# A change to a kernel

A Trainium2 kernel in Tile. Each change is traced through the code before it is run; then its result is given, and at the end why.

## The inputs

From the reference program:

~~~python
D_MODEL = 1024
BATCH = 1
SEQ = 512
DEPTH = 1
DEC_BATCH = 8
DEC_SEQ = 4
PAST_LEN = 4096
PAGE_SIZE = 128
LRU_WIDTH = D_MODEL // 2
LRU_HEADS = 8
LRU_HEAD_DIM = LRU_WIDTH // LRU_HEADS
LRU_CONV = 4
LRU_C = 8.0
SC_WIDTH = D_MODEL // 2
SC_CONV = 3
SSM_WIDTH = D_MODEL // 2
SSM_GROUP = 16
SSM_GROUPS = SSM_WIDTH // SSM_GROUP
SSM_STATE = 64
N_BRANCH = 3
D_FF = 4 * D_MODEL
N_IN = 2 * LRU_WIDTH + 3 * SC_WIDTH + SSM_WIDTH + N_BRANCH * D_MODEL
SPLITS = [LRU_WIDTH, 2 * LRU_WIDTH, 2 * LRU_WIDTH + SC_WIDTH, 2 * LRU_WIDTH + 2 * SC_WIDTH,
          2 * LRU_WIDTH + 3 * SC_WIDTH, 2 * LRU_WIDTH + 3 * SC_WIDTH + SSM_WIDTH]
ALPHA = (2 * DEPTH) ** 0.25
BETA = (8 * DEPTH) ** -0.25
LN_EPS = 1e-5
kernel_name = "hybrid_rglru_shortconv_s5_step"
F32 = jnp.float32
_first_inputs = setup_inputs
_narrow_inputs = setup_inputs
~~~

## The kernel

This version passes the check below. Parts that the changes do not touch are left out, as marked.

~~~python
import math
from contextlib import ExitStack
import numpy as np
import concourse.bass as bass
import concourse.tile as tile
from concourse import mybir
from concourse._compat import with_exitstack
from concourse.masks import make_identity
F32 = mybir.dt.float32
F32R = mybir.dt.float32r
I32 = mybir.dt.int32
AF = mybir.ActivationFunctionType
ALU = mybir.AluOpType
MUL, ADD, SUB = ALU.mult, ALU.add, ALU.subtract
D = 1024
NB, NS = 8, 4
TS = NB * NS
TP = 512
T = TS + TP
H2 = T // 2
HA = TS + TP // 2
HB = TP // 2
KT = D // 128
NCH = T // 4
ALPHA = 2.0 ** 0.25
EPS = 1e-5
MAGIC = 12582912.0
DFF = 4096
NG = DFF // 512
RAHEAD = 2
W2 = 1
AH1 = 4
UA = [13, 15, 17, 19, 21, 22, 24, 25]
UB = [a + 1 for a in UA]
UC = [a + (2 if a > 18 else 3) for a in UA]
UP = [max(a - 3, UB[i - 2] if i > 1 else 0) for i, a in enumerate(UA)]
K4_FIRST = {"a": (3,), "c": ()}
CP = {}
_o = 0
for _n, _w in (("caw", 16), ("cab", 4), ("gxb", 4), ("gab", 4), ("lam", 4), ("cbw", 12), ("glb", 4),
               ("l1g", 8), ("l1b", 8), ("slc", 96), ("slh", 32), ("ssc", 64),
               ("are", 16), ("aim", 16), ("ldt", 16), ("d", 16), ("h0r", 128), ("h0i", 128)):
    CP[_n] = (_o, _w)
    _o += _w
NCP = _o
ST = {"lc": 0, "lh": 108, "sc": 144, "sr": 216, "si": 360}
NST = 504
def z_blocks():
    us = [20, 21, 22, 23]
    xy = [b for c in range(4) for b in (c, 4 + c)]
    sb = [8, 9, 10, 11]
    cs = [b for c in range(4) for b in (12 + c, 16 + c)]
    return us, xy, sb, cs
@with_exitstack
def kernel_body(ctx: ExitStack, tc: tile.TileContext, I, O):
    nc = tc.nc
    V, S, G, PE = nc.vector, nc.scalar, nc.gpsimd, nc.tensor
    const = ctx.enter_context(tc.tile_pool(name="const", bufs=1))
    slot = ctx.enter_context(tc.tile_pool(name="slot", bufs=14))
    rawp = ctx.enter_context(tc.tile_pool(name="rawp", bufs=3))
    wp = ctx.enter_context(tc.tile_pool(name="wp", bufs=4))
    tp_ = ctx.enter_context(tc.tile_pool(name="tmp", bufs=4))
    small = ctx.enter_context(tc.tile_pool(name="small", bufs=6))
    psb = ctx.enter_context(tc.tile_pool(name="psb", bufs=4, space=bass.MemoryType.PSUM))
    ph1 = ExitStack()
    s1 = ph1.enter_context(tc.tile_pool(name="s1", bufs=1))
    s2 = ph1.enter_context(tc.tile_pool(name="s2", bufs=2))
    def stile(dt=F32, shape=(128, 4, T), name="s"):
        return slot.tile(list(shape), dt, tag="s", name=name)
    def ttile(n=T, name="t"):
        return tp_.tile([128, n], F32, tag="t", name=name)
    def big():
        return psb.tile([128, 2, 512], F32, tag="big", name="big")
    def flat(ps):
        return ps[:, :, 0:H2]
    def two(ap):
        return ap.rearrange("p (h n) -> p h n", h=2)
    NSUB = I["w"].shape[0]
    wst = {"raw": 0, "sub": 0, "r": {}, "hl": {}, "wp2": None, "cnt": -1, "ahead": 2, "lim": 38}
    def w_load(i):
        r = rawp.tile([128, 1024], F32, tag="raw", name="raw")
        nc.sync.dma_start(out=r, in_=I["w"][i])
        wst["r"][i] = r
    def w_raw(i):
        while wst["raw"] <= min(i + RAHEAD, NSUB - 1):
            w_load(wst["raw"])
            wst["raw"] += 1
    def w_split(i, pool=None):
        w_raw(i)
        r = wst["r"].pop(i)
        h, l = wtile(pool)
        S.copy(h, r)
        V.tensor_tensor(l, r, h.bitcast(F32), op=SUB)
        wst["hl"][i] = (h, l)
    def wtile(pool=None):
        if pool is None:
            pool = wp
            if wst["wp2"] is not None:
                wst["cnt"] += 1
                if wst["cnt"] % (4 + W2) >= 4:
                    pool = wst["wp2"]
        h = pool.tile([128, 1024], F32R, tag="wh", name="wh")
        l = pool.tile([128, 1024], F32R, tag="wl", name="wl")
        return h, l
    def wget(i, ahead=None):
        ahead = wst["ahead"] if ahead is None else ahead
        while wst["sub"] <= min(i + ahead, wst["lim"] - 1):
            w_split(wst["sub"])
            wst["sub"] += 1
        return wst["hl"].pop(i)
    cur = [0]
    def wnext(ahead=None):
        r = wget(cur[0], ahead)
        cur[0] += 1
        return r
    def mm3(pairs, first, last, wh, wl, xh, xl):
        for oi, (w, x) in enumerate(((wh, xh), (wh, xl), (wl, xh))):
            for out, a, b in pairs:
                PE.matmul(out, w, x[:, a:b], start=first and oi == 0, stop=last and oi == 2)
    HALVES = ((0, H2), (H2, T))
    PHALVES = ((0, HA), (HA, T))
    def outs_flat(ps):
        return [(ps[:, h, 0:H2], h * H2, (h + 1) * H2) for h in range(2)]
    def outs_p(ps):
        return [(ps[:, 0, 0:HA], 0, HA), (ps[:, 1, TS:HA], HA, T)]
    warm = const.tile([128, 1], F32, name="warm")
# ... lines 127 to 131 left out
    cp = const.tile([128, NCP], F32, name="cp")
    gw = const.tile([128, 2, 4, 128], F32, name="gw")
    def C(n, a=0, b=None):
        o, w = CP[n]
        return cp[:, o + a:o + (w if b is None else b)]
    st = const.tile([128, NST], F32, name="st")
    st_lc = st[:, 0:108].rearrange("p (c b k) -> p c b k", c=4, b=9)
    st_lh = st[:, 108:144].rearrange("p (c b) -> p c b", c=4)
    st_sc = st[:, 144:216].rearrange("p (c b k) -> p c b k", c=4, b=9)
    st_sr = st[:, 216:360].rearrange("p (j b) -> p j b", j=16)
    st_si = st[:, 360:504].rearrange("p (j b) -> p j b", j=16)
    UW = 384
    wu = {}
    for q in range(4):
        r = rawp.tile([128, 1024], F32, tag="raw", name="raw")
# ... lines 147 to 153 left out
        h = wp.tile([128, 1024], F32R, tag="wh", name="wh")
        l = wp.tile([128, 1024], F32R, tag="wl", name="wl")
# ... lines 156 to 167 left out
    ident = const.tile([128, 128], F32, name="ident")
    make_identity(nc, ident)
    def X(k):
        return xh[k // 4][:, k % 4], xl[k // 4][:, k % 4]
    U = stile(shape=(128, 16, NCH), name="U")
    us_t = stile(shape=(128, 4, 4, NCH), name="us_t")
    def us_evac(ct, ps):
        for h in range(2):
            src = ps[:, h, 0:H2].rearrange("p (n s) -> p s n", s=4)
            dst = us_t[:, ct, :, h * (NCH // 2):(h + 1) * (NCH // 2)]
            (S.copy if h else V.tensor_copy)(dst, src)
    ups = [big() for _ in range(3)]
    for q in range(4):
        h, l = wu[q]
# ... lines 182 to 187 left out
    for ct in range(3):
        us_evac(ct, ups[ct])
    def tt(e, o, a, b, op):
        e.tensor_tensor(o, a, b, op=op)
    def ts(e, o, a, s0, s1_, op0, op1=None):
        if op1 is None:
            e.tensor_scalar(o, a, s0, None, op0=op0)
        else:
            e.tensor_scalar(o, a, s0, s1_, op0=op0, op1=op1)
    def ptile(n, name, dt=F32):
        return const.tile([128, n], dt, name=name)
    scr = {"o": 0}
    def stemp(n):
        o = scr["o"]
        scr["o"] += n
        return scr["t"][:, o:o + n]
    def precise_exp(dst, v, n, name):
        k = stemp(n)
        r = stemp(n)
# ... lines 207 to 219 left out
    P = {}
    def params():
# ... lines 222 to 230 left out
        sp = stemp(4)
# ... lines 232 to 241 left out
        V.scalar_tensor_tensor(sp, sp, 2.0, sq, op0=MUL, op1=ADD)
# ... lines 243 to 267 left out
        for c in (c1, c2v, c3):
            V.scalar_tensor_tensor(angf, kk, -c, angf, op0=MUL, op1=ADD)
        r2 = stemp(128)
        sn = const.tile([128, 8, 16], F32, name="sn")
        cn = const.tile([128, 8, 16], F32, name="cn")
        snf = sn.rearrange("p f j -> p (f j)")
        cnf = cn.rearrange("p f j -> p (f j)")
        tt(V, r2, angf, angf, MUL)
        f = [1.0 / math.factorial(i) for i in range(13)]
        ts(V, snf, r2, f[9], -f[7], MUL, ADD)
        for c in (f[5], -f[3], 1.0):
            tt(V, snf, snf, r2, MUL)
            ts(V, snf, snf, c, None, ADD)
        tt(V, snf, snf, angf, MUL)
        ts(V, cnf, r2, -f[10], f[8], MUL, ADD)
        for c in (-f[6], f[4], -f[2], 1.0):
            tt(V, cnf, cnf, r2, MUL)
# ... lines 285 to 301 left out
        A_r = const.tile([128, 16, 4], F32, name="A_r")
        A_i = const.tile([128, 16, 4], F32, name="A_i")
        F_r = const.tile([128, 16, 4], F32, name="F_r")
        F_i = const.tile([128, 16, 4], F32, name="F_i")
        u1, u2 = stemp(16), stemp(16)
        def cmul(orr, oi, ar, ai, br, bi):
            tt(V, u1, ar, br, MUL)
            tt(V, u2, ai, bi, MUL)
            tt(V, orr, u1, u2, SUB)
            tt(V, u1, ar, bi, MUL)
            tt(V, u2, ai, br, MUL)
            tt(V, oi, u1, u2, ADD)
# ... lines 314 to 338 left out
        P.update(A_r=A_r, A_i=A_i, F_r=F_r, F_i=F_i, rho=rho, cn=cn, sn=sn)
    def etable():
        E_r = stile(shape=(128, 16, 128), name="E_r")
        E_i = stile(shape=(128, 16, 128), name="E_i")
        cn, sn = P["cn"], P["sn"]
        G.memset(E_r[:, :, 0:1], 1.0)
        G.memset(E_i[:, :, 0:1], 0.0)
        et = stile(shape=(128, 2, 16, 64), name="Et")
        t1, t2 = et[:, 0], et[:, 1]
        for m in range(7):
            n = 1 << m
            cb = cn[:, m + 1].unsqueeze(2).to_broadcast([128, 16, n])
            sb_ = sn[:, m + 1].unsqueeze(2).to_broadcast([128, 16, n])
            er, ei = E_r[:, :, 0:n], E_i[:, :, 0:n]
            a, b = t1[:, :, 0:n], t2[:, :, 0:n]
            tt(G, a, er, cb, MUL)
            tt(G, b, ei, sb_, MUL)
            tt(G, E_r[:, :, n:2 * n], a, b, SUB)
            tt(G, a, er, sb_, MUL)
            tt(G, b, ei, cb, MUL)
            tt(G, E_i[:, :, n:2 * n], a, b, ADD)
        P.update(E_r=E_r, E_i=E_i)
    ZC, YT = [], []
    SU = {}
    ssr = const.tile([128, 16, NB], F32, name="ssr")
    ssi = const.tile([128, 16, NB], F32, name="ssi")
    def ssm_pre(u):
        j0 = 2 * u
        bc = s1.tile([128, 2, 4, 32], F32, tag="bc", name="bc", bufs=2)
        nc.sync.dma_start(out=bc, in_=I["bc"][:, j0:j0 + 2])
        wt = s1.tile([128, 2, 2, 4, 32], F32, tag="wt", name="wt")
        oo = s2.tile([128, 2, 2, 4, 32], F32, tag="oo", name="oo")
        t1 = s1.tile([128, 2, 4, 32], F32, tag="xc", name="sp1")
        t2 = s1.tile([128, 2, 4, 32], F32, tag="xd", name="sp2")
        nci = s2.tile([128, 2, 32], F32, tag="nci", name="nci")
        sh = [128, 2, 4, 32]
        def cb(x):
            return x[:, j0:j0 + 2].unsqueeze(3).to_broadcast(sh)
        def bb(i):
            return bc[:, :, i].unsqueeze(2).to_broadcast(sh)
        Fr, Fi, Ar, Ai = cb(P["F_r"]), cb(P["F_i"]), cb(P["A_r"]), cb(P["A_i"])
        ts(G, nci, bc[:, :, 3], -1.0, None, MUL)
        nb = nci.unsqueeze(2).to_broadcast(sh)
        tt(G, t1, Fr, bb(0), MUL)
        tt(G, t2, Fi, bb(1), MUL)
        tt(G, wt[:, 0], t1, t2, SUB)
        tt(G, t1, Fr, bb(1), MUL)
        tt(G, t2, Fi, bb(0), MUL)
        tt(G, wt[:, 1], t1, t2, ADD)
        tt(G, t1, Ar, bb(2), MUL)
        tt(G, t2, Ai, nb, MUL)
        tt(G, oo[:, 0], t1, t2, ADD)
        tt(G, t1, Ar, nb, MUL)
        tt(G, t2, Ai, bb(2), MUL)
        tt(G, oo[:, 1], t1, t2, SUB)
        SU[u] = {"bc": bc, "wt": wt, "oo": oo, "nci": nci}
    def ssm_a(u):
        q = SU[u]
        wt, bc, nci = q["wt"], q["bc"], q["nci"]
        pb = big()
        wps, kps = pb[:, 0], pb[:, 1]
        for r in range(2):
            for j in range(2):
                o = (2 * r + j) * 128
                PE.transpose(wps[:, o:o + 128], wt[:, r, j].rearrange("p s c -> p (s c)"), ident)
        W = s1.tile([128, 2, 2, 128], F32, tag="W", name="W")
        S.copy(W.rearrange("p r j n -> p (r j n)"), wps)
        for j in range(2):
            o = kps[:, 32 * j:32 * j + 32]
            PE.matmul(o, wt[:, 0, j].rearrange("p s c -> p (s c)"), bc[:, j, 2], start=True, stop=False)
            PE.matmul(o, wt[:, 1, j].rearrange("p s c -> p (s c)"), nci[:, j], start=False, stop=True)
        M = s1.tile([128, 2, 128], F32, tag="M", name="M")
        G.memset(M, 0.0)
        n = 0
        for s in range(4):
            for sp in range(s, 4):
                qd = 3 - (sp - s)
                dst = M[32 * s:32 * s + 32, :, 32 * sp:32 * sp + 32]
                src = kps[32 * qd:32 * qd + 32, 0:64].rearrange("p (j c) -> p j c", j=2)
                (S.copy if n % 2 else V.tensor_copy)(dst, src)
                n += 1
        for j in range(2):
            V.scalar_tensor_tensor(M[:, j], ident, C("d", 2 * u + j, 2 * u + j + 1), M[:, j], op0=MUL, op1=ADD)
        q["W"], q["M"] = W, M
    def ssm_b(u):
        q = SU[u]
        W = q["W"]
        j0 = 2 * u
        sps = []
        pb = big()
        for r in range(2):
            b = pb[:, r]
            for j in range(2):
                PE.matmul(b[:, j * NCH:(j + 1) * NCH], W[:, r, j], U[:, j0 + j], start=True, stop=True)
            sps.append(b[:, 0:2 * NCH].rearrange("p (j n) -> p j n", j=2))
        V.tensor_copy(ssr[:, j0:j0 + 2], sps[0][:, :, 0:NB])
        V.tensor_copy(ssi[:, j0:j0 + 2], sps[1][:, :, 0:NB])
        sr, si = sps[0][:, :, NB:], sps[1][:, :, NB:]
        er, ei = P["E_r"][:, j0:j0 + 2], P["E_i"][:, j0:j0 + 2]
        X_ = s1.tile([128, 2, 2, 128], F32, tag="X", name="X")
        a = s1.tile([128, 2, 128], F32, tag="xa", name="xa")
        b = s1.tile([128, 2, 128], F32, tag="xb", name="xb")
        c = s1.tile([128, 2, 128], F32, tag="xc", name="xc")
        d = s1.tile([128, 2, 128], F32, tag="xd", name="xd")
        tt(V, a, sr, er, MUL)
        tt(V, b, si, ei, MUL)
        tt(V, c, si, er, MUL)
        tt(V, d, sr, ei, MUL)
        tt(V, X_[:, 0], a, b, ADD)
        tt(V, X_[:, 1], c, d, SUB)
        for j in range(2):
            rb = P["rho"][:, j0 + j:j0 + j + 1].to_broadcast([128, 128])
            for r in range(2):
                V.tensor_tensor_scan(X_[:, r, j], rb, X_[:, r, j], 0.0, op0=MUL, op1=ADD)
        HP = s2.tile([128, 2, 2, 137], F32, tag="HP", name="HP")
        G.memset(HP[:, :, :, 8:9], 0.0)
        G.tensor_copy(HP[:, 0, :, 0:NB], C("h0r", 8 * j0, 8 * j0 + 16).rearrange("p (j b) -> p j b", j=2))
        G.tensor_copy(HP[:, 1, :, 0:NB], C("h0i", 8 * j0, 8 * j0 + 16).rearrange("p (j b) -> p j b", j=2))
        tt(V, a, er, X_[:, 0], MUL)
        tt(V, b, ei, X_[:, 1], MUL)
        tt(V, c, er, X_[:, 1], MUL)
        tt(V, d, ei, X_[:, 0], MUL)
        tt(G, HP[:, 0, :, 9:137], a, b, SUB)
        tt(G, HP[:, 1, :, 9:137], c, d, ADD)
        S.copy(st_sr[:, j0:j0 + 2, 8:9], HP[:, 0, :, 136:137])
        S.copy(st_si[:, j0:j0 + 2, 8:9], HP[:, 1, :, 136:137])
        q["HP"] = HP
    def ssm_c(u):
        q = SU.pop(u)
        M, oo, HP = q["M"], q["oo"], q["HP"]
        b = big()
        y = b[:, 0, 0:2 * NCH].rearrange("p (j n) -> p j n", j=2)
        for j in range(2):
            PE.matmul(y[:, j], M[:, j], U[:, 2 * u + j], start=True, stop=False)
            PE.matmul(y[:, j], oo[:, 0, j].rearrange("p s c -> p (s c)"), HP[:, 0, j, 0:NCH], start=False, stop=False)
            PE.matmul(y[:, j], oo[:, 1, j].rearrange("p s c -> p (s c)"), HP[:, 1, j, 0:NCH], start=False, stop=True)
        if not YT:
            YT.append(stile(shape=(128, 16, NCH), name="Y"))
        Y = YT[0]
        S.activation(Y[:, 2 * u:2 * u + 2], y, AF.Gelu_apprx_tanh)
    def z_move(jj):
        if not ZC:
            ZC.append(stile(shape=(128, 4, 4, NCH), name="zc"))
        zc = ZC[0]
        for s in range(4):
            nc.sync.dma_start(out=zc[32 * jj:32 * jj + 32, :, s], in_=YT[0][32 * s:32 * s + 32, jj:16:4])
    def ssm_state():
        a4r = P["A_r"][:, :, 3].unsqueeze(2).to_broadcast([128, 16, NB])
        a4i = P["A_i"][:, :, 3].unsqueeze(2).to_broadcast([128, 16, NB])
        h0r = C("h0r").rearrange("p (j b) -> p j b", j=16)
        h0i = C("h0i").rearrange("p (j b) -> p j b", j=16)
        a = s1.tile([128, 16, NB], F32, tag="xa", name="fa")
        b = s1.tile([128, 16, NB], F32, tag="xb", name="fb")
        tt(G, a, a4r, h0r, MUL)
        tt(G, b, a4i, h0i, MUL)
        tt(G, a, a, b, SUB)
        tt(G, st_sr[:, :, 0:NB], a, ssr, ADD)
        tt(G, a, a4r, h0i, MUL)
        tt(G, b, a4i, h0r, MUL)
        tt(G, a, a, b, ADD)
        tt(G, st_si[:, :, 0:NB], a, ssi, ADD)
    def z_tile(outs):
        h, l = wnext()
        for k in range(KT):
            a, b = X(k)
            sl = slice(k * 128, k * 128 + 128)
            mm3(outs, k == 0, k == KT - 1, h[:, sl], l[:, sl], a, b)
# ... lines 506 to 509 left out
    def u_move(jj):
        for sx in range(4):
            nc.sync.dma_start(out=U[32 * sx:32 * sx + 32, jj:16:4], in_=us_t[32 * jj:32 * jj + 32, :, sx])
    SL, SH_, SSC = C("slc"), C("slh"), C("ssc")
    aT = stile(name="aT")
    bx = stile(name="bx")
    gy = stile(name="gy")
    xcs = {}
    def a_conv(ct, ps):
        xp = ttile(571, "xp")
        xs = xp[:, 0:56].rearrange("p (b k) -> p b k", b=NB)
        V.tensor_copy(xs[:, :, 0:3], SL[:, 24 * ct:24 * ct + 24].rearrange("p (b k) -> p b k", b=NB))
        V.memset(xp[:, 56:59], 0.0)
        S.copy(xs[:, :, 3:7], ps[:, 0, 0:TS].rearrange("p (b s) -> p b s", b=NB))
        S.copy(two(xp[:, 59:571]), ps[:, :, TS:HA])
        S.copy(st_lc[:, ct, 0:NB], xs[:, :, 4:7])
        S.copy(st_lc[:, ct, NB], xp[:, 568:571])
        def w(k):
            return C("caw", 4 * k + ct, 4 * k + ct + 1)
        acc = ttile(568, "cacc")
        V.tensor_scalar(acc, xp[:, 0:568], w(0), C("cab", ct, ct + 1), op0=MUL, op1=ADD)
        for k in (1, 2):
            V.scalar_tensor_tensor(acc, xp[:, k:568 + k], w(k), acc, op0=MUL, op1=ADD)
        xc = ttile(T, "xc")
        V.scalar_tensor_tensor(xc[:, 0:TS].rearrange("p (b s) -> p b s", b=NB), xs[:, :, 3:7], w(3),
                               acc[:, 0:56].rearrange("p (b k) -> p b k", b=NB)[:, :, 0:4], op0=MUL, op1=ADD)
        V.scalar_tensor_tensor(xc[:, TS:T], xp[:, 59:571], w(3), acc[:, 56:568], op0=MUL, op1=ADD)
        xcs[ct] = xc
    def a_gate(ct):
        xc = xcs.pop(ct)
        hb, c2 = P["hb"], P["c2"]
        tx = ttile(T, "tx")
        for g in range(2):
# ... lines 543 to 545 left out
            if g == 0:
                S.activation(two(tx), flat(ps), AF.Tanh, bias=hb[:, ct:ct + 1], scale=0.5)
                V.scalar_tensor_tensor(bx[:, ct], tx, 1.0, xc, op0=ADD, op1=MUL)
            else:
                ta = ttile(T, "ta")
                S.activation(two(ta), flat(ps), AF.Tanh, bias=hb[:, 4 + ct:5 + ct], scale=0.5)
                S.activation(aT[:, ct], ta, AF.Tanh, bias=c2[:, ct:ct + 1], scale=c2[:, ct:ct + 1])
    AQ = {}
    def a_sqrt():
        AQ["q"] = stile(name="q")
        S.activation(AQ["q"], aT, AF.Sqrt, scale=-1.0)
    def a_coef(ct):
        r = ttile(T, "r")
        ts(G, r, aT[:, ct], -1.0, 1.0, MUL, ADD)
        V.reciprocal(r, r)
        ts(G, aT[:, ct], r, 2.0, -1.0, MUL, ADD)
        tt(V, r, r, AQ["q"][:, ct], MUL)
        tt(V, bx[:, ct], bx[:, ct], r, MUL)
    def a_scan():
        tm = s1.tile([128, 4, NB], F32, tag="tm", name="tm")
        prev = C("slh").rearrange("p (c b) -> p c b", c=4)
        for s in range(4):
            tt(V, tm, aT[:, :, s:TS:4], prev, MUL)
            prev = bx[:, :, s:TS:4]
            tt(V, prev, tm, prev, ADD)
        S.copy(st_lh[:, :, 0:NB], prev)
        for ct in range(4):
            V.tensor_tensor_scan(bx[:, ct, TS:T], aT[:, ct, TS:T], bx[:, ct, TS:T], 0.0, op0=MUL, op1=ADD)
        S.copy(st_lh[:, :, NB:NB + 1], bx[:, :, T - 1:T])
    def a_out(ct):
        tt(V, gy[:, ct], gy[:, ct], bx[:, ct], MUL)
        if ct == 0:
            AQ["ah"], AQ["al"] = stile(F32R, name="ah"), stile(F32R, name="al")
        S.copy(AQ["ah"][:, ct], gy[:, ct])
        tt(V, AQ["al"][:, ct], gy[:, ct], AQ["ah"][:, ct].bitcast(F32), SUB)
    side = {}
    def at(i, f, *a):
        side.setdefault(i, []).append((f, a))
    def run_side(i):
        for f, a in side.pop(i, []):
            f(*a)
    for u in range(8):
        at(UP[u], ssm_pre, u)
        at(UA[u], ssm_a, u)
        at(UB[u], ssm_b, u)
        at(UC[u], ssm_c, u)
    for jj in range(4):
        at(1 + jj, u_move, jj)
        at(30 + jj, z_move, jj)
    for ct in range(4):
        at(2 * ct + 2, a_gate, ct)
        at(9 + ct, a_coef, ct)
        at(14 + ct, a_out, ct)
    at(2, etable)
    side[9].insert(0, (a_sqrt, ()))
    at(13, a_scan)
    at(UB[7], ssm_state)
    at(UC[7], lambda: x_load())
    ti = 0
    for ct in range(4):
        ps = big()
# ... lines 607 to 613 left out
        run_side(ti)
        ti += 1
    sbt = stile(name="sbt")
    for ct in range(4):
        ps = big()
        z_tile(outs_flat(ps))
        S.copy(two(sbt[:, ct]), flat(ps))
        run_side(ti)
        ti += 1
    bh, bl = stile(F32R, name="bh"), stile(F32R, name="bl")
    for ct in range(4):
        ps = big()
        z_tile(outs_p(ps))
        sc = ttile(T, "sc")
        S.copy(sc[:, 0:TS], ps[:, 0, 0:TS])
        S.copy(two(sc[:, TS:T]), ps[:, :, TS:HA])
        run_side(ti)
        ti += 1
        ps = big()
        z_tile(outs_p(ps))
        up = ttile(562, "up")
        us_ = up[:, 0:48].rearrange("p (b k) -> p b k", b=NB)
        V.tensor_copy(us_[:, :, 0:2], SSC[:, 16 * ct:16 * ct + 16].rearrange("p (b k) -> p b k", b=NB))
        V.memset(up[:, 48:50], 0.0)
        tt(V, us_[:, :, 2:6], ps[:, 0, 0:TS].rearrange("p (b s) -> p b s", b=NB),
           sc[:, 0:TS].rearrange("p (b s) -> p b s", b=NB), MUL)
        tt(V, two(up[:, 50:562]), ps[:, :, TS:HA], two(sc[:, TS:T]), MUL)
        S.copy(st_sc[:, ct, 0:NB], us_[:, :, 4:6])
        S.copy(st_sc[:, ct, NB], up[:, 560:562])
        def w(k):
            return C("cbw", 4 * k + ct, 4 * k + ct + 1)
        acc = ttile(560, "bacc")
        V.tensor_scalar(acc, up[:, 0:560], w(0), None, op0=MUL)
        V.scalar_tensor_tensor(acc, up[:, 1:561], w(1), acc, op0=MUL, op1=ADD)
        vv = ttile(T, "vv")
        V.scalar_tensor_tensor(vv[:, 0:TS].rearrange("p (b s) -> p b s", b=NB), us_[:, :, 2:6], w(2),
                               acc[:, 0:48].rearrange("p (b k) -> p b k", b=NB)[:, :, 0:4], op0=MUL, op1=ADD)
        V.scalar_tensor_tensor(vv[:, TS:T], up[:, 50:562], w(2), acc[:, 48:560], op0=MUL, op1=ADD)
        tt(V, vv, vv, sbt[:, ct], MUL)
        S.copy(bh[:, ct], vv)
        tt(V, bl[:, ct], vv, bh[:, ct].bitcast(F32), SUB)
        run_side(ti)
        ti += 1
    N1, N2 = slice(0, H2), slice(H2, T)
    X0 = [[t[i] for t in (xh, xl)] for i in range(2)]
    xq = []
    def x_load():
        for i in range(2):
            xq.append(stile(name="xq"))
            nc.sync.dma_start(out=xq[i], in_=I["xT"][:, 4 * i:4 * i + 4])
    def t_put(t):
        d = stile(F32R, shape=(128, 2, 4, H2), name="Tt")
        S.copy(d[:, 0], t)
        V.tensor_tensor(d[:, 1], t, d[:, 0].bitcast(F32), op=SUB)
        return d
    def t_sum(i):
        a, b = xq
        d, e = ((a, N1), (a, N2), (b, N2), (b, N1))[i], ((a, N2), (b, N2), (b, N2), (b, N1))[i]
        f = (d, d, (a, N1), (b, N2))[i]
        d, e, f = (x[:, :, n] for x, n in (d, e, f))
        tt(V, d, e, f, SUB)
    def t_puts():
        a, b = xq
        return [t_put(x[:, :, n]) for x, n in ((a, N1), (b, N2), (a, N2), (b, N1))]
    def t_make(x):
        sr = srp.tile([128, 2, 4, H2], F32, tag="sr", name="sr")
        u, v = sr[:, 0], sr[:, 1]
        tt(V, u, x[0][:, :, N2], x[0][:, :, N1], SUB)
        r = [t_put(u)]
        tt(V, v, x[1][:, :, N2], u, SUB)
        r.append(t_put(v))
        tt(V, u, x[1][:, :, N2], x[0][:, :, N2], SUB)
        r.append(t_put(u))
        tt(V, v, x[1][:, :, N1], v, SUB)
        r.append(t_put(v))
        return r
    wq = {"prep": [], "n": 0, "live": 0, "t": [], "cap": 4 + W2, "pool": {}, "free": []}
    def pump():
        while wq["live"] < wq["cap"] and wq["n"] < len(wq["prep"]):
            wq["t"].append(wq["prep"][wq["n"]]())
            wq["n"] += 1
            wq["live"] += 1
        if wq["n"] == len(wq["prep"]):
            while wq["live"] < wq["cap"] and wst["sub"] < wst["lim"]:
                w_split(wst["sub"], wq["free"].pop(0))
                wst["sub"] += 1
                wq["live"] += 1
    def take():
        pump()
        return wq["t"].pop(0)
    def done(W):
        wq["live"] -= 1
        wq["free"].append(wq["pool"].pop(id(W[0])))
        pump()
    def raw(i, j):
        w_raw(j)
        return wst["r"][i]
    def split(src, n=1024):
        pool = wq["free"].pop(0)
        h, l = wtile(pool)
        wq["pool"][id(h)] = pool
        S.copy(h[:, 0:n], src)
        V.tensor_tensor(l[:, 0:n], src, h[:, 0:n].bitcast(F32), op=SUB)
        return h, l
    def ready(i):
        W = wst["hl"].pop(i)
        wq["pool"][id(W[0])] = wq["free"].pop(-1)
        return W
    def add_plain(i):
        wq["prep"].append(lambda: ready(i) if i in wst["hl"] else split(raw(i, i)))
    def add_pair(i):
        sd = {}
        def p_s():
            a, b = raw(i, i), raw(i + 1, i)
            sr = srp.tile([128, 2048], F32, tag="sr", name="sr")
            A11, A12, A21, A22 = a[:, 0:512], a[:, 512:], b[:, 0:512], b[:, 512:]
            S1, S2, S3, S4 = (sr[:, 512 * q:512 * q + 512] for q in range(4))
            tt(G, S1, A21, A22, ADD)
            tt(G, S2, S1, A11, SUB)
            tt(G, S3, A11, A21, SUB)
            tt(G, S4, A12, S2, SUB)
            sd["s"] = sr
            return split(sr[:, 0:1024])
        wq["prep"] += [lambda: split(raw(i, i)), p_s, lambda: split(sd["s"][:, 1024:]),
                       lambda: split(raw(i + 1, i)[:, 512:], 512)]
    def prod(out, W, o, x):
        h, l = W
        for k in range(4):
            sl = slice(o + 128 * k, o + 128 * k + 128)
            for oi, (w, y) in enumerate(((h, x[0]), (h, x[1]), (l, x[0]))):
                PE.matmul(out, w[:, sl], y[:, k], start=k == 0 and oi == 0, stop=k == 3 and oi == 2)
    def pair7(X, Tt):
        t = [ttile(T, "rl") for _ in range(2)]
        uu = upp.tile([128, 4, H2], F32, tag="uu", name="uu")
        p1, u2, u3, u4 = (uu[:, i] for i in range(4))
        def Tx(i):
            return [Tt[i][:, 0], Tt[i][:, 1]]
        def mk():
            return big()[:, 0, 0:H2]
# ... lines 753 to 783 left out
    def k4(ps_outs, W, c, kh, kl):
        h, l = W
        for k in range(4):
            sl = slice(k * 256 + c * 128, k * 256 + c * 128 + 128)
            mm3(ps_outs, k == 0, k == 3, h[:, sl], l[:, sl], kh[:, k], kl[:, k])
    def merge_b(kh, kl):
        nonlocal ti
        W = None
        for mt in range(8):
            g = big()
            z_tile(outs_flat(g))
            if mt % 2 == 0:
                W = wnext()
            p = big()
            k4(outs_flat(p), W, mt % 2, kh, kl)
            th = ttile(T, "th")
            S.activation(two(th), flat(g), AF.Tanh, scale=0.5)
            V.scalar_tensor_tensor(two(M_(mt)), two(th), 1.0, flat(p), op0=ADD, op1=MUL)
            run_side(ti)
            ti += 1
    def merge7(kh, kl, k4f, pl, out=None):
        nonlocal ti
        def prj():
            W = take()
            r = []
            for e in range(2):
                r.append(big())
                k4(outs_flat(r[e]), W, e, kh, kl)
            done(W)
            return r
        for q in range(4):
# ... lines 815 to 817 left out
            elif q in pl:
                ps, t, g = [], [ttile(T, "t") for _ in range(2)], []
                for e in range(2):
                    g.append(big())
                    W = take()
# ... lines 823 to 845 left out
    def M_(mt):
        return m[mt // 4][:, mt % 4]
    merge_b(bh, bl)
    ph1.close()
    srp = ctx.enter_context(tc.tile_pool(name="srp", bufs=1))
    upp = ctx.enter_context(tc.tile_pool(name="upp", bufs=1))
    wst["wp2"] = ctx.enter_context(tc.tile_pool(name="wp2", bufs=W2))
# ... lines 853 to 887 left out
    for ct in range(4):
# ... lines 889 to 891 left out
    W = None
    for ct in range(4):
        if ct % 2 == 0:
            W = take()
# ... lines 896 to 902 left out
        S.activation(two(th), flat(ps), AF.Tanh, bias=P["hb"][:, 8 + ct:9 + ct], scale=0.5)
        V.scalar_tensor_tensor(th, th, 1.0, zt, op0=ADD, op1=MUL)
# ... lines 905 to 907 left out
        V.scalar_tensor_tensor(dv, tv, 0.5, cv.bitcast(F32), op0=MUL, op1=SUB)
# ... lines 909 to 918 left out
    def pair_ap(t, mp, a, b):
        return t[mp // 2][:, 2 * (mp % 2):2 * (mp % 2) + 2, a:b]
    TOK = ((0, 32), (32, 160), (160, 288), (288, 416), (416, 544))
    L = {}
    epst = const.tile([128, 1], F32, name="epst")
    V.memset(epst, EPS)
    l1g = const.tile([128, 8], F32, name="l1g")
    ts(V, l1g, C("l1g"), -0.5, None, MUL)
    def ln_T(t):
        c0, c1 = TOK[t]
        n = c1 - c0
        tp = big()
        for ft in range(8):
            o = 128 * (ft % 4)
            PE.transpose(tp[0:n, ft // 4, o:o + 128], x1[ft // 4][:, ft % 4, c0:c1], ident)
        bs = small.tile([128, 2, 6], F32, tag="bs", name="bs")
        for h in range(2):
            V.bn_stats(bs[0:n, h], tp[0:n, h])
        L[t] = [n, tp, bs]
    def ln_rstd(n, bs):
        mv = small.tile([128, 2], F32, tag="mv", name="mv")
        V.bn_aggr(mv[0:n], bs[0:n])
        rs = small.tile([128, 4], F32, tag="rs", name="rs")
        v, y, q, nm = (rs[0:n, i:i + 1] for i in range(4))
        mu = mv[0:n, 0:1]
        S.activation(y, mv[0:n, 1:2], AF.Sqrt, bias=epst[0:n])
        ts(V, v, mv[0:n, 1:2], EPS, None, ADD)
        V.reciprocal(y, y)
        V.scalar_tensor_tensor(q, y, v, y, op0=MUL, op1=MUL)
        V.scalar_tensor_tensor(y, q, 3.0, y, op0=SUB, op1=MUL)
        return mu, y, nm
    def ln1_N(t):
        n, tp, bs = L[t]
        mu, y, nm = ln_rstd(n, bs)
        V.scalar_tensor_tensor(nm, mu, -1.0, y, op0=MUL, op1=MUL)
        xn = stile(shape=(128, 2, 512), name="xn")
        S.activation(xn[0:n], tp[0:n], AF.Identity, bias=nm, scale=y)
        L[t] = [n, xn]
    def ln1_B(t):
# ... lines 958 to 970 left out
        for a in range(2):
            S.copy(x1h[a][:, :, c0:c1], x1[a][:, :, c0:c1])
            tt(G, x1l[a][:, :, c0:c1], x1[a][:, :, c0:c1], x1h[a][:, :, c0:c1].bitcast(F32), SUB)
    def kmm(outs, W, nk, kw, c, xs, k0, K):
        h, l = W
        for k in range(nk):
            sl = slice(k * kw + c, k * kw + c + 128)
            kk = k0 + k
            mm3(outs, kk == 0, kk == K - 1, h[:, sl], l[:, sl], xs[0][kk // 4][:, kk % 4], xs[1][kk // 4][:, kk % 4])
    def tokmm(out, W, xs, k0, K, c0, first):
        h, l = W
        for k in range(2):
            kk = k0 + k
            xa, xb = (x[kk // 4][:, kk % 4, c0:c0 + 128] for x in xs)
            sl = slice(512 * k, 512 * k + 512)
            for oi, (x, w) in enumerate(((xa, h), (xa, l), (xb, h))):
                PE.matmul(out, x, w[:, sl], start=first and kk == 0 and oi == 0, stop=kk == K - 1 and oi == 2)
    def wo_A():
        for mp in range(4):
            ps = big()
            for e in range(2):
                kmm([(ps[:, e, 0:HA], 0, HA)], wnext(), KT, 128, 0, (mh, ml), 0, KT)
            r = pair_ap(x1, mp, 0, HA)
            V.scalar_tensor_tensor(r, r, ALPHA, ps[:, :, 0:HA], op0=MUL, op1=ADD)
    bsB = [small.tile([128, 2, 6], F32, tag="bs", name="bs") for _ in range(2)]
    wob = {}
    def wo_B(i):
# ... lines 998 to 1000 left out
        W = wnext()
# ... lines 1002 to 1046 left out
    def up_pair(g, q):
        if g not in fs:
            fs[g] = ([stile(F32R, name="fh")], [stile(F32R, name="fl")])
        fh, fl = fs[g][0][0], fs[g][1][0]
        t = pair7(X1, Tt1)
        for e in range(2):
            f, v = 2 * q + e, t[e]
            S.activation(v, v, AF.Relu)
            S.activation(v, v, AF.Square)
            S.copy(fh[:, f], v)
            tt(V, fl[:, f], v, fh[:, f].bitcast(F32), SUB)
    def down_mp(g, mp, W):
        for e in range(2):
            ps = big()
            kmm(outs_flat(ps), W, 4, 256, 128 * e, fs[g], 0, 4)
            dst = two(x1[mp // 2][:, 2 * (mp % 2) + e])
            V.scalar_tensor_tensor(dst, dst, ALPHA if g == 0 else 1.0, flat(ps), op0=MUL, op1=ADD)
# ... lines 1064 to 1072 left out
    for g in range(2, NG):
        for q in range(2):
            for mp in (2 * q, 2 * q + 1):
                W = take()
# ... lines 1077 to 1081 left out
    def downh(Ws, g, a, b, ln=()):
        n = b - a
        for mp in range(4):
            ps = big()
            for e in range(2):
                kmm([(ps[:, e, 0:n], a, b)], Ws[mp], 4, 256, 128 * e, fs[g], 0, 4)
            r = pair_ap(x1, mp, a, b)
            V.tensor_tensor(r, r, ps[:, :, 0:n], op=ADD)
            if mp < len(ln):
                ln_T(ln[mp])
                ln2_N(ln[mp])
# ... lines 1093 to 1112 left out
    def wslot():
        i = cur[0]
        cur[0] += 1
        assert wst["sub"] == i
        w_raw(i)
        wst["sub"] += 1
        r = wst["r"].pop(i)
        t = stile(F32R, shape=(128, 2, 1024), name="w7")
        S.copy(t[:, 0], r)
        V.tensor_tensor(t[:, 1], r, t[:, 0].bitcast(F32), op=SUB)
        return t[:, 0], t[:, 1]
    def toklast(out, c, c0):
        for e in range(2):
            h, l = W7[2 * c + e]
            for k in range(4):
                xa, xb = (x[0][:, k, c0:c0 + 128] for x in fs[g7])
                sl = slice(256 * k, 256 * k + 256)
                for oi, (x, w) in enumerate(((xa, h), (xa, l), (xb, h))):
                    PE.matmul(out[:, 256 * e:256 * e + 256], x, w[:, sl], start=False, stop=e == 1 and k == 3 and oi == 2)
# ... lines 1132 to 1142 left out
    for t in (3, 4):
        c0, c1 = TOK[t]
        ps = [big() for _ in range(2)]
        bs = small.tile([128, 2, 6], F32, tag="bs", name="bs")
# ... lines 1147 to 1153 left out
def _layout(i):
    f = np.float32
    def A(n):
        return np.asarray(i[n], dtype=f)
# ... lines 1158 to 1160 left out
    def k8(w, cols):
        return w[:, cols].reshape(8, 128, -1).transpose(1, 0, 2).reshape(128, -1)
    def blk(w, b):
        return k8(w, slice(128 * b, 128 * b + 128))
    def k4(w, c):
        return w[:, 256 * c:256 * c + 256].reshape(4, 128, 256).transpose(1, 0, 2).reshape(128, 1024)
    us, xy, sb, cs = z_blocks()
# ... lines 1168 to 1170 left out
        subs.append(np.concatenate([u3[q], np.zeros((128, 256), f)], axis=1))
# ... lines 1172 to 1175 left out
    def merge(base, p, k4f=None):
        for q in range(4):
            z = [blk(w_in, base + 2 * q), blk(w_in, base + 2 * q + 1)]
            w4 = [k4(p, q)]
            if k4f is None:
                subs.extend(z[:1] + w4 + z[1:])
            else:
                subs.extend(w4 + z if q in k4f else z + w4)
# ... lines 1184 to 1197 left out
    def ups(g):
        for b in range(4):
            subs.append(blk(mu, 4 * g + b))
    def downs(g):
        for c in range(4):
            subs.append(k4(md[512 * g:512 * g + 512], c))
# ... lines 1204 to 1215 left out
    def fm(v):
        return v.reshape(-1, 128).T
    def gp(v):
        return v.reshape(16, 128).T
    cols = {
# ... lines 1221 to 1229 left out
        "d": np.tile(A("ssm_d")[0].reshape(16, 32).T, (4, 1)),
# ... lines 1231 to 1252 left out
def _unlayout(y, st):
    lc = st[:, 0:108].reshape(128, 4, 9, 3).transpose(2, 3, 1, 0).reshape(9, 3, 512)
    lh = st[:, 108:144].reshape(128, 4, 9).transpose(2, 1, 0).reshape(9, 512)
    sc = st[:, 144:216].reshape(128, 4, 9, 2).transpose(2, 3, 1, 0).reshape(9, 2, 512)
    sr = st[:, 216:360].reshape(128, 16, 9).transpose(2, 1, 0).reshape(9, 32, 64)
    si = st[:, 360:504].reshape(128, 16, 9).transpose(2, 1, 0).reshape(9, 32, 64)
    ys, yp = y[:TS].reshape(NB, NS, D), y[TS:].reshape(1, TP, D)
    states = (lc, lh, sc, sr, si)
    return (yp, ys) + tuple(np.ascontiguousarray(s[8:9][None]) for s in states) + \
        tuple(np.ascontiguousarray(s[0:8][None]) for s in states)
def kernel(**inputs):
# ... lines 1264 to 1268 left out
    I = {k: nc.dram_tensor(f"in_{k}_dram", v.shape, F32, kind="ExternalInput").ap() for k, v in lay.items()}
    O = {
        "y": nc.dram_tensor("out_0_dram", (T, D), F32, kind="ExternalOutput").ap(),
        "st": nc.dram_tensor("out_1_dram", (128, NST), F32, kind="ExternalOutput").ap(),
# ... lines 1273 to 1278 left out
~~~

## The check

Each version is built for the chip and then run in the instruction-level simulator with its race detector on. The run must end, and the outputs must be finite and agree with the reference within bounds. A version can fail by a data race, a semaphore race, a deadlock, NaN or inf, wrong values, a read of memory that it has not written, or a refusal by the build. The simulator fills memory that was never written with NaN and refuses most reads of bytes that still belong to an earlier tile. Tile gives a tile its slot at its first write; tiles of one tag take their slots in the order in which the code first writes them, while other ready work may be reordered; a deadlock over slots is found when the kernel is built. The race detector takes semaphore waits and drains, with what follows from them, as order. Queue order serves between TensorE's matmuls and transposes, except in the row-tile case below; on another engine it does not order a compute instruction's write after an earlier compute instruction's read, whatever the distance. It also counts as data races, when nothing orders them, two engines on one PSUM bank and 32-partition quadrant, reads included; two matmuls from different row tiles of one tiling mode into one bank and quadrant; and two Pool instructions in which different Q7 cores both read or both write the same 16 partitions, the cores being counted from each operand's start partition. A wait on an engine's compute instruction covers its earlier compute instructions. Most reads of SBUF or PSUM bytes last written under another tensor's name are refused, padding included.

## Change 1, to the kernel above

~~~diff
--- before.py
+++ after.py
@@ -30,10 +30,10 @@
 RAHEAD = 2
 W2 = 1
 AH1 = 4
-UA = [13, 15, 17, 19, 21, 22, 24, 25]
+UA = [10, 13, 16, 18, 20, 21, 23, 24]
 UB = [a + 1 for a in UA]
 UC = [a + (2 if a > 18 else 3) for a in UA]
-UP = [max(a - 3, UB[i - 2] if i > 1 else 0) for i, a in enumerate(UA)]
+UP = [max(a - 3, UA[i - 1] if i else 0) for i, a in enumerate(UA)]
 K4_FIRST = {"a": (3,), "c": ()}
 CP = {}
 _o = 0
@@ -175,7 +175,7 @@
         for h in range(2):
             src = ps[:, h, 0:H2].rearrange("p (n s) -> p s n", s=4)
             dst = us_t[:, ct, :, h * (NCH // 2):(h + 1) * (NCH // 2)]
-            (S.copy if h else V.tensor_copy)(dst, src)
+            S.copy(dst, src)
     ups = [big() for _ in range(3)]
     for q in range(4):
         h, l = wu[q]
@@ -268,10 +268,8 @@
         for c in (c1, c2v, c3):
             V.scalar_tensor_tensor(angf, kk, -c, angf, op0=MUL, op1=ADD)
         r2 = stemp(128)
-        sn = const.tile([128, 8, 16], F32, name="sn")
-        cn = const.tile([128, 8, 16], F32, name="cn")
-        snf = sn.rearrange("p f j -> p (f j)")
-        cnf = cn.rearrange("p f j -> p (f j)")
+        snf, cnf = stemp(128), stemp(128)
+        sn, cn = (x.rearrange("p (f j) -> p f j", f=8) for x in (snf, cnf))
         tt(V, r2, angf, angf, MUL)
         f = [1.0 / math.factorial(i) for i in range(13)]
         ts(V, snf, r2, f[9], -f[7], MUL, ADD)
@@ -351,15 +349,19 @@
             sb_ = sn[:, m + 1].unsqueeze(2).to_broadcast([128, 16, n])
             er, ei = E_r[:, :, 0:n], E_i[:, :, 0:n]
             a, b = t1[:, :, 0:n], t2[:, :, 0:n]
-            tt(G, a, er, cb, MUL)
-            tt(G, b, ei, sb_, MUL)
-            tt(G, E_r[:, :, n:2 * n], a, b, SUB)
-            tt(G, a, er, sb_, MUL)
-            tt(G, b, ei, cb, MUL)
-            tt(G, E_i[:, :, n:2 * n], a, b, ADD)
+            e = V if m < 4 else G
+            tt(e, a, er, cb, MUL)
+            tt(e, b, ei, sb_, MUL)
+            tt(e, E_r[:, :, n:2 * n], a, b, SUB)
+            tt(e, a, er, sb_, MUL)
+            tt(e, b, ei, cb, MUL)
+            tt(e, E_i[:, :, n:2 * n], a, b, ADD)
         P.update(E_r=E_r, E_i=E_i)
     ZC, YT = [], []
     SU = {}
+    MM = [s1.tile([128, 2, 128], F32, tag=f"M{i}", name="M") for i in range(2)]
+    for M_z in MM:
+        G.memset(M_z, 0.0)
     ssr = const.tile([128, 16, NB], F32, name="ssr")
     ssi = const.tile([128, 16, NB], F32, name="ssi")
     def ssm_pre(u):
@@ -368,8 +370,7 @@
         nc.sync.dma_start(out=bc, in_=I["bc"][:, j0:j0 + 2])
         wt = s1.tile([128, 2, 2, 4, 32], F32, tag="wt", name="wt")
         oo = s2.tile([128, 2, 2, 4, 32], F32, tag="oo", name="oo")
-        t1 = s1.tile([128, 2, 4, 32], F32, tag="xc", name="sp1")
-        t2 = s1.tile([128, 2, 4, 32], F32, tag="xd", name="sp2")
+        t2 = s1.tile([128, 2, 4, 32], F32, tag="sp", name="sp")
         nci = s2.tile([128, 2, 32], F32, tag="nci", name="nci")
         sh = [128, 2, 4, 32]
         def cb(x):
@@ -379,18 +380,11 @@
         Fr, Fi, Ar, Ai = cb(P["F_r"]), cb(P["F_i"]), cb(P["A_r"]), cb(P["A_i"])
         ts(G, nci, bc[:, :, 3], -1.0, None, MUL)
         nb = nci.unsqueeze(2).to_broadcast(sh)
-        tt(G, t1, Fr, bb(0), MUL)
-        tt(G, t2, Fi, bb(1), MUL)
-        tt(G, wt[:, 0], t1, t2, SUB)
-        tt(G, t1, Fr, bb(1), MUL)
-        tt(G, t2, Fi, bb(0), MUL)
-        tt(G, wt[:, 1], t1, t2, ADD)
-        tt(G, t1, Ar, bb(2), MUL)
-        tt(G, t2, Ai, nb, MUL)
-        tt(G, oo[:, 0], t1, t2, ADD)
-        tt(G, t1, Ar, nb, MUL)
-        tt(G, t2, Ai, bb(2), MUL)
-        tt(G, oo[:, 1], t1, t2, SUB)
+        for d, x, y, p, q, op in ((wt[:, 0], Fr, bb(0), Fi, bb(1), SUB), (wt[:, 1], Fr, bb(1), Fi, bb(0), ADD),
+                                  (oo[:, 0], Ar, bb(2), Ai, nb, ADD), (oo[:, 1], Ar, nb, Ai, bb(2), SUB)):
+            tt(G, d, x, y, MUL)
+            tt(G, t2, p, q, MUL)
+            tt(G, d, d, t2, op)
         SU[u] = {"bc": bc, "wt": wt, "oo": oo, "nci": nci}
     def ssm_a(u):
         q = SU[u]
@@ -401,22 +395,18 @@
             for j in range(2):
                 o = (2 * r + j) * 128
                 PE.transpose(wps[:, o:o + 128], wt[:, r, j].rearrange("p s c -> p (s c)"), ident)
-        W = s1.tile([128, 2, 2, 128], F32, tag="W", name="W")
-        S.copy(W.rearrange("p r j n -> p (r j n)"), wps)
         for j in range(2):
             o = kps[:, 32 * j:32 * j + 32]
             PE.matmul(o, wt[:, 0, j].rearrange("p s c -> p (s c)"), bc[:, j, 2], start=True, stop=False)
             PE.matmul(o, wt[:, 1, j].rearrange("p s c -> p (s c)"), nci[:, j], start=False, stop=True)
-        M = s1.tile([128, 2, 128], F32, tag="M", name="M")
-        G.memset(M, 0.0)
-        n = 0
+        W = s1.tile([128, 2, 2, 128], F32, tag="W", name="W")
+        S.copy(W.rearrange("p r j n -> p (r j n)"), wps)
+        M = MM[u % 2]
         for s in range(4):
             for sp in range(s, 4):
                 qd = 3 - (sp - s)
-                dst = M[32 * s:32 * s + 32, :, 32 * sp:32 * sp + 32]
-                src = kps[32 * qd:32 * qd + 32, 0:64].rearrange("p (j c) -> p j c", j=2)
-                (S.copy if n % 2 else V.tensor_copy)(dst, src)
-                n += 1
+                S.copy(M[32 * s:32 * s + 32, :, 32 * sp:32 * sp + 32],
+                       kps[32 * qd:32 * qd + 32, 0:64].rearrange("p (j c) -> p j c", j=2))
         for j in range(2):
             V.scalar_tensor_tensor(M[:, j], ident, C("d", 2 * u + j, 2 * u + j + 1), M[:, j], op0=MUL, op1=ADD)
         q["W"], q["M"] = W, M
@@ -424,28 +414,19 @@
         q = SU[u]
         W = q["W"]
         j0 = 2 * u
-        sps = []
         pb = big()
         for r in range(2):
-            b = pb[:, r]
             for j in range(2):
-                PE.matmul(b[:, j * NCH:(j + 1) * NCH], W[:, r, j], U[:, j0 + j], start=True, stop=True)
-            sps.append(b[:, 0:2 * NCH].rearrange("p (j n) -> p j n", j=2))
-        V.tensor_copy(ssr[:, j0:j0 + 2], sps[0][:, :, 0:NB])
-        V.tensor_copy(ssi[:, j0:j0 + 2], sps[1][:, :, 0:NB])
-        sr, si = sps[0][:, :, NB:], sps[1][:, :, NB:]
-        er, ei = P["E_r"][:, j0:j0 + 2], P["E_i"][:, j0:j0 + 2]
-        X_ = s1.tile([128, 2, 2, 128], F32, tag="X", name="X")
-        a = s1.tile([128, 2, 128], F32, tag="xa", name="xa")
-        b = s1.tile([128, 2, 128], F32, tag="xb", name="xb")
-        c = s1.tile([128, 2, 128], F32, tag="xc", name="xc")
-        d = s1.tile([128, 2, 128], F32, tag="xd", name="xd")
-        tt(V, a, sr, er, MUL)
-        tt(V, b, si, ei, MUL)
-        tt(V, c, si, er, MUL)
-        tt(V, d, sr, ei, MUL)
-        tt(V, X_[:, 0], a, b, ADD)
-        tt(V, X_[:, 1], c, d, SUB)
+                PE.matmul(pb[:, r, j * NCH:(j + 1) * NCH], W[:, r, j], U[:, j0 + j], start=True, stop=True)
+        sv = pb[:, :, 0:2 * NCH].rearrange("p r (j n) -> p r j n", j=2)
+        S.copy(ssr[:, j0:j0 + 2], sv[:, 0, :, 0:NB])
+        S.copy(ssi[:, j0:j0 + 2], sv[:, 1, :, 0:NB])
+        er, ei = (P[n][:, j0:j0 + 2].unsqueeze(1).to_broadcast([128, 2, 2, 128]) for n in ("E_r", "E_i"))
+        X_, x, y = (s1.tile([128, 2, 2, 128], F32, tag=n, name=n) for n in ("X", "xx", "xy"))
+        tt(V, x, sv[:, :, :, NB:], er, MUL)
+        tt(V, y, sv[:, :, :, NB:], ei, MUL)
+        tt(V, X_[:, 0], x[:, 0], y[:, 1], ADD)
+        tt(V, X_[:, 1], x[:, 1], y[:, 0], SUB)
         for j in range(2):
             rb = P["rho"][:, j0 + j:j0 + j + 1].to_broadcast([128, 128])
             for r in range(2):
@@ -454,19 +435,17 @@
         G.memset(HP[:, :, :, 8:9], 0.0)
         G.tensor_copy(HP[:, 0, :, 0:NB], C("h0r", 8 * j0, 8 * j0 + 16).rearrange("p (j b) -> p j b", j=2))
         G.tensor_copy(HP[:, 1, :, 0:NB], C("h0i", 8 * j0, 8 * j0 + 16).rearrange("p (j b) -> p j b", j=2))
-        tt(V, a, er, X_[:, 0], MUL)
-        tt(V, b, ei, X_[:, 1], MUL)
-        tt(V, c, er, X_[:, 1], MUL)
-        tt(V, d, ei, X_[:, 0], MUL)
-        tt(G, HP[:, 0, :, 9:137], a, b, SUB)
-        tt(G, HP[:, 1, :, 9:137], c, d, ADD)
-        S.copy(st_sr[:, j0:j0 + 2, 8:9], HP[:, 0, :, 136:137])
-        S.copy(st_si[:, j0:j0 + 2, 8:9], HP[:, 1, :, 136:137])
+        tt(V, x, X_, er, MUL)
+        tt(V, y, X_, ei, MUL)
+        tt(G, HP[:, 0, :, 9:137], x[:, 0], y[:, 1], SUB)
+        tt(G, HP[:, 1, :, 9:137], x[:, 1], y[:, 0], ADD)
         q["HP"] = HP
     def ssm_c(u):
         q = SU.pop(u)
         M, oo, HP = q["M"], q["oo"], q["HP"]
         b = big()
+        S.copy(st_sr[:, 2 * u:2 * u + 2, 8:9], HP[:, 0, :, 136:137])
+        S.copy(st_si[:, 2 * u:2 * u + 2, 8:9], HP[:, 1, :, 136:137])
         y = b[:, 0, 0:2 * NCH].rearrange("p (j n) -> p j n", j=2)
         for j in range(2):
             PE.matmul(y[:, j], M[:, j], U[:, 2 * u + j], start=True, stop=False)
@@ -487,8 +466,8 @@
         a4i = P["A_i"][:, :, 3].unsqueeze(2).to_broadcast([128, 16, NB])
         h0r = C("h0r").rearrange("p (j b) -> p j b", j=16)
         h0i = C("h0i").rearrange("p (j b) -> p j b", j=16)
-        a = s1.tile([128, 16, NB], F32, tag="xa", name="fa")
-        b = s1.tile([128, 16, NB], F32, tag="xb", name="fb")
+        a = s1.tile([128, 16, NB], F32, tag="sp", name="fa")
+        b = s1.tile([128, 16, NB], F32, tag="W", name="fb")
         tt(G, a, a4r, h0r, MUL)
         tt(G, b, a4i, h0i, MUL)
         tt(G, a, a, b, SUB)
@@ -518,7 +497,7 @@
     def a_conv(ct, ps):
         xp = ttile(571, "xp")
         xs = xp[:, 0:56].rearrange("p (b k) -> p b k", b=NB)
-        V.tensor_copy(xs[:, :, 0:3], SL[:, 24 * ct:24 * ct + 24].rearrange("p (b k) -> p b k", b=NB))
+        S.copy(xs[:, :, 0:3], SL[:, 24 * ct:24 * ct + 24].rearrange("p (b k) -> p b k", b=NB))
         V.memset(xp[:, 56:59], 0.0)
         S.copy(xs[:, :, 3:7], ps[:, 0, 0:TS].rearrange("p (b s) -> p b s", b=NB))
         S.copy(two(xp[:, 59:571]), ps[:, :, TS:HA])
@@ -527,7 +506,7 @@
         def w(k):
             return C("caw", 4 * k + ct, 4 * k + ct + 1)
         acc = ttile(568, "cacc")
-        V.tensor_scalar(acc, xp[:, 0:568], w(0), C("cab", ct, ct + 1), op0=MUL, op1=ADD)
+        S.activation(acc, xp[:, 0:568], AF.Identity, bias=C("cab", ct, ct + 1), scale=w(0))
         for k in (1, 2):
             V.scalar_tensor_tensor(acc, xp[:, k:568 + k], w(k), acc, op0=MUL, op1=ADD)
         xc = ttile(T, "xc")
@@ -554,13 +533,16 @@
     def a_sqrt():
         AQ["q"] = stile(name="q")
         S.activation(AQ["q"], aT, AF.Sqrt, scale=-1.0)
-    def a_coef(ct):
-        r = ttile(T, "r")
+    def a_rec(ct):
+        if "r" not in AQ:
+            AQ["r"] = stile(name="r")
+        r = AQ["r"][:, ct]
         ts(G, r, aT[:, ct], -1.0, 1.0, MUL, ADD)
         V.reciprocal(r, r)
-        ts(G, aT[:, ct], r, 2.0, -1.0, MUL, ADD)
-        tt(V, r, r, AQ["q"][:, ct], MUL)
         tt(V, bx[:, ct], bx[:, ct], r, MUL)
+    def a_coef(ct):
+        ts(G, aT[:, ct], AQ["r"][:, ct], 2.0, -1.0, MUL, ADD)
+        tt(V, bx[:, ct], bx[:, ct], AQ["q"][:, ct], MUL)
     def a_scan():
         tm = s1.tile([128, 4, NB], F32, tag="tm", name="tm")
         prev = C("slh").rearrange("p (c b) -> p c b", c=4)
@@ -594,6 +576,7 @@
         at(30 + jj, z_move, jj)
     for ct in range(4):
         at(2 * ct + 2, a_gate, ct)
+        at(2 * ct + 3, a_rec, ct)
         at(9 + ct, a_coef, ct)
         at(14 + ct, a_out, ct)
     at(2, etable)
@@ -621,6 +604,10 @@
         run_side(ti)
         ti += 1
     bh, bl = stile(F32R, name="bh"), stile(F32R, name="bl")
+    pend = []
+    def b_split(ct, vv):
+        S.copy(bh[:, ct], vv)
+        tt(V, bl[:, ct], vv, bh[:, ct].bitcast(F32), SUB)
     for ct in range(4):
         ps = big()
         z_tile(outs_p(ps))
@@ -633,13 +620,13 @@
         z_tile(outs_p(ps))
         up = ttile(562, "up")
         us_ = up[:, 0:48].rearrange("p (b k) -> p b k", b=NB)
-        V.tensor_copy(us_[:, :, 0:2], SSC[:, 16 * ct:16 * ct + 16].rearrange("p (b k) -> p b k", b=NB))
+        S.copy(us_[:, :, 0:2], SSC[:, 16 * ct:16 * ct + 16].rearrange("p (b k) -> p b k", b=NB))
         V.memset(up[:, 48:50], 0.0)
         tt(V, us_[:, :, 2:6], ps[:, 0, 0:TS].rearrange("p (b s) -> p b s", b=NB),
            sc[:, 0:TS].rearrange("p (b s) -> p b s", b=NB), MUL)
         tt(V, two(up[:, 50:562]), ps[:, :, TS:HA], two(sc[:, TS:T]), MUL)
-        S.copy(st_sc[:, ct, 0:NB], us_[:, :, 4:6])
-        S.copy(st_sc[:, ct, NB], up[:, 560:562])
+        V.tensor_copy(st_sc[:, ct, 0:NB], us_[:, :, 4:6])
+        V.tensor_copy(st_sc[:, ct, NB], up[:, 560:562])
         def w(k):
             return C("cbw", 4 * k + ct, 4 * k + ct + 1)
         acc = ttile(560, "bacc")
@@ -650,10 +637,12 @@
                                acc[:, 0:48].rearrange("p (b k) -> p b k", b=NB)[:, :, 0:4], op0=MUL, op1=ADD)
         V.scalar_tensor_tensor(vv[:, TS:T], up[:, 50:562], w(2), acc[:, 48:560], op0=MUL, op1=ADD)
         tt(V, vv, vv, sbt[:, ct], MUL)
-        S.copy(bh[:, ct], vv)
-        tt(V, bl[:, ct], vv, bh[:, ct].bitcast(F32), SUB)
         run_side(ti)
         ti += 1
+        if ct < 3:
+            at(ti, b_split, ct, vv)
+        else:
+            pend.append(lambda: b_split(3, vv))
     N1, N2 = slice(0, H2), slice(H2, T)
     X0 = [[t[i] for t in (xh, xl)] for i in range(2)]
     xq = []
@@ -792,6 +781,8 @@
         for mt in range(8):
             g = big()
             z_tile(outs_flat(g))
+            while pend:
+                pend.pop()()
             if mt % 2 == 0:
                 W = wnext()
             p = big()
~~~

### Trace

1. The diff, in order.
- `UA`, `UP`: the S5 stages move earlier.
- `us_evac`: all copies go to ScalarE.
- `sn`, `cn`: from const tiles (1024 B) to `stemp` slices.
- `etable`: VectorE for m<4, Pool after.
- `MM`: two persistent tiles, tags M0 and M1, zeroed once.
- `ssm_pre`: one temporary, tag `sp`, with in-place results.
- `ssm_a`: W copy after the kps matmuls; M blocks by ScalarE.
- `ssm_b`: tags `xx` and `xy` replace xa..xd; two-bank PSUM reads.
- `ssm_c`: takes the st copies. `ssm_state`: tags `sp` and `W`.
- `a_conv`: ScalarE copy and Identity activation.
- `a_rec` split from `a_coef`, new slot tile `r`.
- B loop: `b_split` deferred one side index, the last through `pend`; some copies change engine.

2. Schedule by hand. UA = 10,13,16,18,20,21,23,24. UB = 11,14,17,19,21,22,24,25. UC = 13,16,19,21,22,23,25,26. UP = 7,10,13,16,18,20,21,23. Entries under one index run in u order. At 10: `ssm_a(0)`, `ssm_pre(1)`. At 21: c(3), b(4), a(5), pre(6). So `wt` (one slot) is read by a(u) before pre(u+1) writes it, and `W` is read by b(4) before a(5) writes it.

3. Is `MM[u % 2]` overwritten before its reader? a(2)@16 follows c(0)@13; a(3)@18 follows c(1)@16; a(4)@20 follows c(2)@19; a(5) follows c(3) within 21; a(6)@23 follows c(4)@22; a(7)@24 follows c(5)@23. Tile's tracking orders each pair.

4. Does M stay right without a fresh memset? Blocks with sp>=s are copied every time, diagonal ones included. Blocks with sp<s receive only `ident*d + M[:, j]`, which is 0*d+0. They remain zero.

5. Two slots of `oo`. pre(4)@18 wants the slot of oo(2), whose reader c(2) comes at 19. Could this lock? c(2) needs M(2), HP(2) from b(2)@17, U and Y; none depends on pre(4). pre(5)@20 waits for c(3)@21, and pre(6)@21 for c(4)@22, whose b(4) precedes pre(6). pre(4) keeps `wt` and `sp` meanwhile, which c(2) never wants. Other ready work may pass, so no cycle. HP: b(4)@21 after c(2)@19, b(7)@25 after c(5)@23.

6. Arithmetic in `ssm_pre`: oo0 = Ar*bb(2)+Ai*nb, oo1 = Ar*nb-Ai*bb(2), as before. In `ssm_b`, x holds s*er and y holds s*ei for both r: X0 = x0+y1, X1 = x1-y0. After the scans HP0 = x0-y1 and HP1 = x1+y0. All match the old formulas.

7. Shapes. pb[:, :, 0:272] becomes [128,2,2,136]; from NB=8 it is 128 wide, like the broadcast `er`. There are three free dimensions, as the broadcasts in `ssm_pre` have. One input is PSUM, one SBUF; the Trainium skill's PSUM page allows VectorE at most one PSUM tensor. The advanced-details page lets one instruction read several banks.

8. `ssm_state`: fb in tag `W` comes after b(7), earlier in list 25; its 512 B fit the 2048 B slot. fa in `sp` follows pre(7)@23. The st copies in `ssm_c` read HP while it is live.

9. Gate split. List 9 is a_sqrt, a_coef(0), a_rec(3). a_sqrt reads all of aT after a_gate(3)@8. a_rec(3) reads aT[:,3], not overwritten until a_coef(3)@12. Each a_rec precedes its a_coef, and r stays intact for 2r-1. bx*r*q is the same product.

10. `a_conv`: xp 0:568 is written by two ScalarE copies, the 56:59 memset and the 59:571 copy before the activation. Bias and scale are [128,1] operands; `ln1_N` uses the same form.

11. Slot pool, 14 slots. X takes 4. At index 3: X4, us_t, U, gy, aT, bx, E_r, E_i, Et, r = 13, or 14 if the scratch is a slot tile. At 9: X4, U, aT, bx, gy, E_r, E_i, r, sbt, q = 13. At 13, r and q are gone and Y comes: 12; aT leaves after the scan: 11. At 14: ah, al make 13, bh 14, and bl is a fifteenth.

12. Does bl deadlock? It waits for gy or bx, released by a_out(3)@17. vv(0) and vv(1) are held in tag `t` (4 slots). sc(2), up(2) fill it; sc(2) is released after the product; bacc(2) takes its place; vv(2) then waits. a_out(3) needs gy, bx, ah, al, all present, and no `t` tile or PSUM. It can go ahead, free gy and bx, and bl then frees vv(0). No cycle.

13. Later slots: at 24 X4, U, E_r, E_i, ah, al, bh, bl, Y, m0, m1 = 14. E goes after b(7)@25 and U after c(7)@26, so xq fits: 11+2.

14. `b_split(ct)` runs at 14, 16, 18; the last runs from `pend` after the first z_tile of merge_b, before `k4` reads bh. vv is passed or still bound to the last tile.

15. SBUF in bytes, phase 1. slot 14*8704=121856; rawp 12288; wp 32768; tmp 4*2304=9216: 176128. Const: cp 2304, gw 4096, st 2016, ident 512, A/F 1024, ssr/ssi 1024 = 10976. s1: bc 2048, wt 2048, sp 1024, X/xx/xy 6144, W 2048, M 2048, tm 128 = 15488. s2: oo 4096, HP 4416, nci 512 = 9024. small about 768. Total 212384, against about 212,800. Warm, epst and l1g add 96, leaving a little over 300 for the unprinted constants, such as hb, c2 and rho. The change adds 2048 in s1 and gives back 1024 in const. It fits on the printed lines, narrowly.

16. `stemp` capacity and any reset of `scr["o"]` lie in left-out lines of `params`; nothing printed shows an overrun or overwrite. Holding the scratch until `etable` ends creates no cycle in step 11.

17. Engine moves in `etable`, `us_evac`, st_sc: Tile tracks them. In `ssm_a` transposes fill bank 0 and matmuls bank 1, with ScalarE then VectorE behind dependencies. Pool operands all start at partition 0.

18. Weighing: no fault found. The riskiest new access is the deferred write of bl as the fifteenth slot tile, closed by `tt(V, gy[:, ct], gy[:, ct], bx[:, ct], MUL)` in a_out(3), which needs nothing blocked. Remaining doubt is the narrow SBUF total and the unseen scratch size, either of which would be a build refusal. The forecast is a pass.

Verdict before the run: it passes the check (chance of passing: 80 in 100).

### Result

The version passed the check. It also gave the right result on a Trainium2 chip.

## Why change 1 passed

A near version read memory that it had not written, or went out of bounds:

~~~text
RuntimeError: Attempt to read data for sbuf tensor bh_1512 (id: 136) accessed memory that's potentially conflicting with
  - aT_565 (line 69, id: 56)
~~~

From that version to this one:

~~~diff
--- before.py
+++ after.py
@@ -605,4 +605,5 @@
         ti += 1
     bh, bl = stile(F32R, name="bh"), stile(F32R, name="bl")
+    pend = []
     def b_split(ct, vv):
         S.copy(bh[:, ct], vv)
@@ -639,5 +640,8 @@
         run_side(ti)
         ti += 1
-        at(ti, b_split, ct, vv)
+        if ct < 3:
+            at(ti, b_split, ct, vv)
+        else:
+            pend.append(lambda: b_split(3, vv))
     N1, N2 = slice(0, H2), slice(H2, T)
     X0 = [[t[i] for t in (xh, xl)] for i in range(2)]
@@ -778,4 +782,6 @@
             g = big()
             z_tile(outs_flat(g))
+            while pend:
+                pend.pop()()
             if mt % 2 == 0:
                 W = wnext()
~~~

The easiest place to break is the last deferred split. `at(ti, b_split, ct, vv)` is registered after `ti += 1`, so it runs at the next `run_side(ti)`. For `ct` 0, 1 and 2 that call is in the next trip of the same loop, before anything reads `bh`. For `ct` 3 the next call is at the end of the `mt` 0 trip of `merge_b`, after `k4(outs_flat(p), W, mt % 2, kh, kl)` has read `kh[:, 3]` and `kl[:, 3]`.

The near version did this. In program order `bh[:, 3]` had no write before the matmuls, so Tile had no producer to make them wait for. The slot still held bytes of its former tile, and the message says so: the read of `bh_1512` met `aT_565`. That `k4` with k = 3 is the reader is likely, since the message names only the tensors.

Here the `ct` 3 split goes into `pend`, and `while pend: pend.pop()()` runs after the first `z_tile` and before `k4`. The write now precedes the read in the code, and Tile makes the wait. `vv` is still the last trip's tile, and `th` is only taken later. The deciding rule, that a read gets only the producers traced before it, comes from the Tile description and the code; the message confirms it.

The trace in hindsight. The forecast was right. Step 14 decided it: the last split "runs from `pend` after the first z_tile of merge_b, before `k4` reads bh". It did not say what the plain `at` would have done, and step 18 ranked the slot wait of `bl` as riskier. 

Recounted: the UB, UC and UP lists, 15 slot tiles wanted at 14, 14 at 24, and 212384 B against about 212,800 B with a little over 300 B left after 96 more.

The pass settles the doubts of steps 12, 15 and 16: no slot deadlock, the space suffices, and the scratch holds the two new slices. Steps 15 and 16 rested on left-out lines of `params`; the slot counts of step 11 also rest on indices from the partly printed first loop.

To carry over. When a write is deferred through a queue that is drained once per trip, check the last trip separately: find the next drain after the loop and confirm that it stands in the code before the first reader of that slice.
